# A change to a kernel

A Trainium2 kernel in Tile. Each change is traced through the code before it is run; then its result is given, and at the end why.

## The inputs

From the reference program:

~~~python
D_MODEL = 1024
BATCH = 1
SEQ = 256
DEPTH = 1
D_MIX = D_MODEL
POOL_WIDTH = D_MIX // 4
POOL_WINDOWS = (2, 4, 8, 16)
N_POOL_GROUPS = len(POOL_WINDOWS)
POOL_GROUP_DIM = POOL_WIDTH // N_POOL_GROUPS
SSD_WIDTH = D_MIX - POOL_WIDTH
SSD_HEAD_DIM = 64
SSD_HEADS = SSD_WIDTH // SSD_HEAD_DIM
SSD_GROUPS = 4
SSD_HEADS_PER_GROUP = SSD_HEADS // SSD_GROUPS
SSD_STATE = 128
SSD_CONV = 4
SSD_CHUNK = 128
SSD_CONV_DIM = SSD_WIDTH + 2 * SSD_GROUPS * SSD_STATE
IN_PROJ_DIM = POOL_WIDTH + SSD_WIDTH + SSD_CONV_DIM + SSD_HEADS
N_EXPERT_GROUPS = 4
EXPERTS_PER_GROUP = 8
N_EXPERTS = N_EXPERT_GROUPS * EXPERTS_PER_GROUP
TOP_K = 2
EXPERT_FF = 512
MOE_BLOCK = 128
NORM_EPS = 1e-6
MEM_LEN = 256
MLA_NOPE = 128
MLA_ROPE = 64
MLA_V = 128
MLA_HEADS = D_MODEL // MLA_V
MLA_KV_RANK = 256
GLA_HEADS = 4
GLA_DK = D_MODEL // 2 // GLA_HEADS
GLA_DV = D_MODEL // GLA_HEADS
GLA_GATE_RANK = 16
GLA_GATE_NORMALIZER = 16.0
GLA_CHUNK = 64
MEM_HEADS = 4
MEM_DQK = 64
N_BRANCHES = 3
def setup_inputs(seed=0):
    out = dict(first_inputs(seed))
    for name, value in second_inputs(seed + 1).items():
        if name != "x":
            out[name + "_2"] = value
    return out
def setup_inputs(seed=0):
    import zlib
    import numpy as np
    out = dict(_drawn_inputs(seed))
    spreads = {}
    factors = {'conv_b': 2.973,
     'b_group': 8.0,
     'b_router': 3.723,
     'g_mix_2': 3.92,
     'b_gate_2': 27.073,
     'g_ckv_2': 32.594,
     'g_q_nope_2': 35.291,
     'g_k_nope_2': 38.649,
     'g_q_rope_2': 53.38,
     'g_k_rope_2': 47.509,
     'b_gla_gate_2': 25.459,
     'g_gla_out_2': 72.471,
     'g_mem_2': 28.91,
     'g_q_mem_2': 28.091,
     'g_k_mem_2': 22.442,
     'g_ffn_2': 12.485}
    for name, (base, spread) in spreads.items():
        noise = np.random.default_rng([zlib.crc32(name.encode()), seed]).standard_normal(out[name].shape)
        drawn = base * np.exp(spread * noise) if base else spread * noise
        out[name] = __import__('jax').numpy.asarray(drawn.astype(out[name].dtype))
    for name, factor in factors.items():
        out[name] = (out[name] * factor).astype(out[name].dtype)
    return out
~~~

## The kernel

This version passes the check below. Parts that the changes do not touch are left out, as marked.

~~~python
from collections import deque
from contextlib import ExitStack
import numpy as np
import concourse.bass as bass
import concourse.tile as tile
from concourse import mybir
F32 = mybir.dt.float32
F32R = mybir.dt.float32r
I32 = mybir.dt.int32
AF = mybir.ActivationFunctionType
OP = mybir.AluOpType
AX = mybir.AxisListType
T = 256
D = 1024
# ... lines 15 to 17 left out
COLS = {}
# ... lines 19 to 37 left out
class Loader:
# ... lines 39 to 42 left out
    def add(self, *loads, xb=False, cond=False):
        for f in loads:
            self.ready.append([])
            self.plan.append((f, xb, cond, self.ready[-1]))
        self.pump()
    def pump(self):
        i = 0
        while i < len(self.plan) and self.free:
            f, xb, cond, got = self.plan[i]
            fit = [t for t in self.free if (xb or t.shape[1] == RING) and (not cond or t.name in self.written)]
            if not fit or (cond and not self.known):
# ... lines 54 to 56 left out
                continue
# ... lines 58 to 62 left out
            got.append(t)
    def next(self):
        return self.ready.popleft()[0]
# ... lines 66 to 71 left out
class Kern:
# ... lines 73 to 78 left out
    def name(self, s):
        self.uid += 1
        return f"{s}{self.uid}"
    def load(self, src, n):
        return lambda t: self.nc.sync.dma_start(out=t[:, :n], in_=src)
    def pst(self, tag):
        p = self.psmm if tag == "mm" and self.psmm else self.ps
        return p.tile([128, 512], F32, tag="bank", name=self.name(tag))
    def split(self, hi, lo, src, pool=False):
        self.nc.scalar.activation(hi, src, AF.Copy)
        if pool:
            self.nc.gpsimd.tensor_tensor(out=lo, in0=src, in1=hi.bitcast(F32), op=OP.subtract)
        else:
            self.nc.vector.tensor_tensor(out=lo, in0=src, in1=hi.bitcast(F32), op=OP.subtract)
# ... lines 93 to 95 left out
        return self.rsqrt(pool, v, n)
    def rsqrt(self, pool, v, n):
        nc = self.nc
        i = pool.tile([128, n], I32, tag=f"rq_i{n}", name=self.name("rqi"))
        nc.vector.tensor_scalar(i, v.bitcast(I32), 1, None, op0=OP.arith_shift_right)
        y = pool.tile([128, n], F32, tag=self.name("rqy"), bufs=1, name=self.name("rqy"))
        nc.vector.tensor_scalar(y.bitcast(I32), i, -1, 0x5F3759DF, op0=OP.mult, op1=OP.add)
        w = pool.tile([128, n], F32, tag=f"rq_w{n}", name=self.name("rqw"))
# ... lines 104 to 109 stand in the diff
        return y
    def col(self, name, i=0, n=1):
        o, _ = COLS[name]
        return self.pk[:, o + i:o + i + n]
    def row(self, name):
        o, w = ROWS[name]
        return self.rows[:, o:o + w]
    def keep(self, out, src, n, base, sign):
        self.nc.gpsimd.affine_select(out=out, in_=src, pattern=[[sign, n]], compare_op=OP.is_ge, fill=0.0,
                                     base=base, channel_multiplier=-sign)
    def unit(self, v, c0, w):
        k = v.shape[1]
        hi = self.sp.tile([128, 512], F32R, tag="whi", name=self.name("whi"))
        lo = self.sp.tile([128, 512], F32R, tag="wlo", name=self.name("wlo"))
        hv = hi[:, :k * w].rearrange("p (k n) -> p k n", n=w)
        lv = lo[:, :k * w].rearrange("p (k n) -> p k n", n=w)
# ... lines 126 to 130 left out
    def mm_feat(self, out, v, c0, w, xh, xl):
        nc = self.nc
        K = xh.shape[1]
# ... lines 134 to 140 left out
    def mm_tok(self, out, v, c0, w, xh, xl, start=True, stop=True):
        nc = self.nc
        K = xh.shape[1]
        for k in range(K):
            hv, lv = self.unit(v[:, k:k + 1], c0, w)
            f, l = start and k == 0, stop and k == K - 1
            for t in range(2):
                s = slice(t * 128, t * 128 + 128)
# ... lines 149 to 154 left out
    def pst2(self, tag, w):
        return [self.pst(tag)[:, :w] for _ in range(2)]
    def bcast_rows(self, y):
        p = self.pst("aux")
        for t in range(2):
            self.nc.tensor.matmul(p[:, t * 128:t * 128 + 128],
                                  y[:, t:t + 1].to_broadcast([128, 128]), self.ident,
                                  start=True, stop=True)
        return p
    def phase_a(self, lp, ctx):
        nc, tc, a, ld = self.nc, self.tc, self.a, self.ld
        sb = ctx.enter_context(tc.tile_pool(name="pa", bufs=1, side="right"))
        wk = ctx.enter_context(tc.tile_pool(name="pawk", bufs=1, side="right"))
# ... lines 168 to 178 left out
        for i, n in enumerate((524, 512, 512, 512, 512, 256)):
            ld.add(self.load(a["w_in"][:, off:off + 8 * n], 8 * n), xb=n <= 512)
            off += 8 * n
            if i == 0:
                nc.sync.dma_start(out=self.cst, in_=a["cst"])
                nc.sync.dma_start(out=self.rows, in_=a["rows"].to_broadcast([128, NROW]))
# ... lines 185 to 216 left out
        for t in range(2):
            nc.tensor.matmul(ss[:, t:t + 1], sq[:, 0, t * 128:t * 128 + 128], self.ones, start=True, stop=True)
        r1 = self.rsqrt_cols(wk, ss[:, 0:2], 2, 1.0 / D)
        mod = lp.tile([128, 48], F32, name="mod")
        adaps = {}
        def ada_part(p, q):
# ... lines 223 to 226 left out
            ch = ld.next()
# ... lines 228 to 231 left out
            for kk in range(nk):
                k = nk * q_ + kk
                for c in range(4):
                    self.last = nc.tensor.matmul(ps[32 * c:32 * c + 32, :],
                                                 sc[:, k:k + 1].to_broadcast([128, 32]),
# ... lines 237 to 244 left out
            else:
                nc.scalar.activation(st, ps, AF.Copy)
            tp = self.pst("aux")[:, :nb * 128]
            for j in range(nb):
                nc.tensor.transpose(tp[:, j * 128:j * 128 + 128], st[:, j * 128:j * 128 + 128],
                                    self.ident)
            m = p * 16 if p else 8 * (q == 1)
            o = COLS["b_ada"][0] + m
            nc.vector.tensor_tensor(
                out=mod[:, m:m + 4 * nb].rearrange("p (c j) -> p c j", j=nb),
# ... lines 255 to 262 left out
        nc.vector.tensor_tensor(out=xn, in0=xT,
                                in1=r1p[:, None, :T].to_broadcast([128, KT, T]), op=OP.mult)
        ada_part(0, 1)
        scp = lp.tile([128, 16], F32, name="scp")
        nc.vector.tensor_scalar(scp[:, 0:8], mod[:, 8:16], 1.0, None, op0=OP.add)
# ... lines 268 to 278 left out
        def conv(ps, blk, pool=False):
# ... lines 280 to 282 left out
            for s, j in ((1, 2), (2, 1), (3, 0)):
                if pool:
                    w = w1p.tile([128, T], F32, tag="cvt", name=self.name("cvw"))
                    nc.scalar.activation(w[:, s:], ps[:, :T - s], AF.Copy, scale=cw(j))
# ... lines 287 to 293 left out
        ch0 = ld.next()
# ... lines 295 to 303 left out
        for m in range(4):
            if m > 1:
                ada_part(0, m)
            if m == 3:
                hh = self.act.tile([128, KT, T], F32R, tag="hh", name="hh")
                hl = self.act.tile([128, KT, T], F32R, tag="hl", name="hl")
                for k in range(KT):
                    nc.vector.tensor_scalar(xn[:, k], xn[:, k], scp[:, k:k + 1], mod[:, k:k + 1],
                                            op0=OP.mult, op1=OP.add)
                    self.split(hh[:, k], hl[:, k], xn[:, k], pool=k % 3 == 2)
            nc.scalar.activation(xbc[:, 6 + m], feat(ch, 12 + 128 * m, h0h, h0l), AF.Copy)
# ... lines 315 to 327 left out
        for g, w in enumerate((2, 4, 8, 16)):
            nc.gpsimd.memset(band[:, g], 1.0 / w)
            nc.vector.reciprocal(band[:, g, 0:w], self.iota1[:, 0:w])
            for o, n in ((0, 256), (256, 128)):
# ... lines 332 to 334 left out
                nc.gpsimd.tensor_tensor(out=r[:, 0:128], in0=r[:, 0:128], in1=self.ident, op=OP.subtract)
        psr, psd = self.pst("mm"), self.pst("aux")
        for q in range(2):
            for o, c0, n in ((psr, 12, 512), (psd, 0, 12)):
                for i in range(4):
                    k = 4 * q + i
                    nc.tensor.matmul(o[32 * i:32 * i + 32, 0:n], mod[:, k:k + 1].to_broadcast([128, 32]),
                                     ch[:, k, c0:c0 + n], start=q == 0, stop=q == 1)
        shr = wk.tile([128, 524], F32, name="shr")
        nc.scalar.activation(shr[:, 0:512], psr, AF.Copy, scale=1.0 / 32)
        nc.vector.tensor_scalar(shr[:, 512:524], psd[:, 0:12], 1.0 / 32, None, op0=OP.mult)
        psh = self.pst("aux")
        for m in range(5):
            n = min(128, 524 - 128 * m)
            nc.tensor.matmul(psh[0:n, m:m + 1], shr[:, 128 * m:128 * m + n], self.ones, start=True, stop=True)
# ... lines 350 to 358 left out
        ch0 = ld.next()
# ... lines 360 to 363 left out
        for t in range(2):
            nc.tensor.transpose(ptd[:, t * 12:t * 12 + 12], dts[:, t * 128:t * 128 + 128],
                                self.ident[0:12, 0:12])
        sm = lambda n: s1p.tile([128, 24], F32, name=self.name(n))
        v = sm("dtv")
        nc.vector.tensor_tensor(out=v.rearrange("p (t h) -> p t h", h=12),
                                in0=ptd[:, 0:24].rearrange("p (t h) -> p t h", h=12),
                                in1=self.row("dt_bias")[:, None, :].to_broadcast([128, 2, 12]),
# ... lines 372 to 392 left out
        nc.vector.scalar_tensor_tensor(
            dta.rearrange("p (t h) -> p t h", h=12), dt.rearrange("p (t h) -> p t h", h=12), -1.0,
            ae[:, None, :].to_broadcast([128, 2, 12]), op0=OP.mult, op1=OP.mult)
# ... lines 396 to 402 left out
        for t in range(2):
            nc.tensor.transpose(pct[0:12, t * 128:t * 128 + 128], acs[:, t * 12:t * 12 + 12],
                                self.ident)
# ... lines 406 to 413 left out
        nc.vector.tensor_copy(sel, self.ident[0:12, 0:12])
# ... lines 415 to 422 left out
        for g in range(4):
            pc = self.pst("aux")
            nc.tensor.matmul(pc[:, 0:256], xbc[:, 6 + g, 0:128], xbc[:, 10 + g], start=True, stop=True)
            nc.tensor.matmul(pc[:, 256:384], xbc[:, 6 + g, 128:256], xbc[:, 10 + g, 128:256],
                             start=True, stop=True)
            nc.vector.tensor_tensor(out=cb[:, g], in0=pc[:, 0:384], in1=msk, op=OP.mult)
        xdt = s2p.tile([128, 2, 768], F32, name="xdt")
        def xblock(m, v, c0):
            conv(feat(v, c0), m)
            pt = self.pst("aux")
            for t in range(2):
                nc.tensor.transpose(pt[:, t * 128:t * 128 + 128],
                                    xbc[:, m, t * 128:t * 128 + 128], self.ident)
            nc.vector.tensor_tensor(
# ... lines 437 to 439 left out
                .to_broadcast([128, 2, 2, 64]), op=OP.mult)
        ch0 = ld.next()
# ... lines 442 to 447 left out
        ch0 = ld.next()
# ... lines 449 to 452 left out
        for t in range(2):
            nc.scalar.activation(u_tok[:, t], pu[t], AF.Copy)
# ... lines 455 to 460 left out
        def heads(b):
            ms = []
            for hi_ in range(2):
# ... lines 464 to 466 left out
                for i in range(2):
                    nc.tensor.matmul(pr[:, 0:384], sel[:, h:h + 1].to_broadcast([12, 128]),
                                     acsr[i], start=i == 0, stop=i == 1)
                sg = w1p.tile([128, 384], F32, tag="sg", name=self.name("sg"))
                nc.vector.tensor_scalar(sg[:, 0:256], pr[:, 0:256], acs[:, h:h + 1], 0.0,
                                        op0=OP.subtract, op1=OP.min)
                nc.vector.tensor_scalar(sg[:, 256:384], pr[:, 256:384], acs[:, 12 + h:13 + h], 0.0,
                                        op0=OP.subtract, op1=OP.min)
# ... lines 475 to 477 left out
                ms.append(m_)
# ... lines 479 to 497 left out
        z0, z1 = ld.next(), None
        for m in range(6):
# ... lines 500 to 504 left out
            elif m == 3:
                ld.give(z0)
                adas(7)
                z1 = ld.next()
# ... lines 509 to 526 left out
        for b in range(2):
# ... lines 528 to 535 left out
            nc.scalar.activation(pl_, pp[:, :256], AF.Copy)
# ... lines 537 to 539 left out
        for b in range(6):
            pb = self.pst("aux")
            for t in range(2):
                for q in range(2):
                    g = t * 4 + (2 * b + q) // 3
                    nc.tensor.matmul(pb[q * 64:q * 64 + 64, t * 128:t * 128 + 128],
                                     rg[:, g:g + 1].to_broadcast([128, 64]), self.ident,
# ... lines 547 to 553 left out
        nc.vector.tensor_scalar(scp[:, 8:16], mod[:, 32:40], 1.0, None, op0=OP.add)
        wr = self.col("wr", 0, 288).rearrange("p (k n) -> p k n", n=36)
        wrs = sb.tile([128, KT, 36], F32, name="wrs")
        nc.vector.tensor_tensor(out=wrs, in0=wr, in1=scp[:, 8:16, None].to_broadcast([128, KT, 36]), op=OP.mult)
        pb = self.pst("aux")
        for k in range(KT):
            nc.tensor.matmul(pb[:, 0:36], mod[:, 24 + k:25 + k].to_broadcast([128, 128]), wr[:, k],
# ... lines 561 to 570 left out
        for m in range(KT):
            if m % 4 == 0:
                ch0 = ld.next()
# ... lines 574 to 577 left out
            nc.vector.scalar_tensor_tensor(x1T[:, m], ps[:, :T], mod[:, 16 + m:17 + m],
# ... lines 579 to 588 left out
        for t in range(2):
            self.last = nc.tensor.matmul(ss[:, t:t + 1], sq1[:, t * 128:t * 128 + 128], self.ones, start=True,
                                         stop=True)
        self.r2 = r2 = self.rsqrt_cols(lp, ss[:, 0:2], 2, 1.0 / D)
        self.L = L = lp.tile([128, 2, 36], F32, name="L")
        for t in range(2):
            nc.vector.scalar_tensor_tensor(L[:, t], pl_[:, t * 36:t * 36 + 36], r2[:, t:t + 1], br,
                                           op0=OP.mult, op1=OP.add)
        self.x1T, self.mod, self.scp = x1T, mod, scp
    def routing(self, sb, wk):
        nc, tc = self.nc, self.tc
# ... lines 600 to 651 stand in the diff
            nc.tensor.matmul(pk[:, n:2 * n], self.onesq, M[:, 0], start=True, stop=False)
            self.rank = nc.tensor.matmul(pk[:, n:2 * n], self.stri, M[:, 1], start=False, stop=True)
            self.last = nc.vector.scalar_tensor_tensor(
# ... lines 655 to 673 stand in the diff
        MT = wk.tile([128, 512], F32, tag="hT", name="MT")[0:32, 0:T]
        nc.scalar.activation(MT, pm[0:32, 0:256], AF.Copy)
        ic = sb.tile([32, 2], F32, name="ic")
        nc.vector.tensor_copy(ic[:, 0:1], self.pidx[0:32])
        nc.vector.tensor_copy(ic[:, 1:2], pc[0:32, 0:1])
        kc = sb.tile([32, 1], F32, name="kc")
        nc.vector.scalar_tensor_tensor(kc, ic[:, 1:2], 32.0, ic[:, 0:1], op0=OP.mult, op1=OP.subtract)
        kr = sb.tile([32, 32], F32, name="kr")
        nc.vector.scalar_tensor_tensor(kr, pc[0:32, 32:64], 32.0, self.iota[0:32, 0:32], op0=OP.mult,
                                       op1=OP.subtract)
        nc.vector.tensor_scalar(kr, kr, kc, None, op0=OP.is_gt)
        rk = sb.tile([32, 1], F32, name="rk")
        nc.vector.tensor_reduce(rk, kr[:, 4:32], axis=AX.X, op=OP.add)
# ... lines 687 to 689 left out
        yield
# ... lines 691 to 700 left out
        yield
        ranks(self.R, Mp, 32)
        ov = sb.tile([1, 32], F32, name="ov")
        nc.vector.tensor_tensor(out=ov, in0=pm[0:1, 96:128], in1=self.slots, op=OP.subtract)
        o2 = sb.tile([1, 16], F32, name="o2")
        nc.vector.tensor_reduce(o2, ov.rearrange("p (a b) -> p a b", b=2), axis=AX.X, op=OP.max)
        nc.vector.tensor_scalar(self.idc[:, 64:80], o2, 0.0, None, op0=OP.max)
        nc.vector.tensor_reduce(ov[:, 0:1], ov, axis=AX.X, op=OP.max)
        nc.vector.tensor_scalar(self.idc[:, 80:81], ov[:, 0:1], 0.0, None, op0=OP.max)
        s1 = lambda n: sb.tile([128, 2], F32, name=self.name(n))
        ge = sb.tile([128, 2, 4], F32, name="ge")
        nc.vector.tensor_tensor(out=ge, in0=gl, in1=gm[:, :, None].to_broadcast([128, 2, 4]), op=OP.subtract)
# ... lines 713 to 723 stand in the diff
        nc.vector.tensor_scalar(q, q, 2.0, None, op0=OP.mult)
# ... lines 725 to 737 stand in the diff
            nc.tensor.transpose(pm[0:32, t * 128:t * 128 + 128], Gu[:, t], self.ident)
        GT = wk.tile([128, 512], F32, tag="hT", name="GT")[0:32, 0:T]
        nc.scalar.activation(GT, pm[0:32, 0:256], AF.Copy)
        yield
        pm = self.pst("aux")
        for t in range(2):
            nc.tensor.matmul(pm[:, t * 32:t * 32 + 32], GT[:, t * 128:t * 128 + 128], P, start=True, stop=True)
        nc.vector.tensor_copy(self.G.rearrange("p t e -> p (t e)"), pm[:, 0:64])
# ... lines 746 to 769 left out
    def moe_start(self):
        self.moe = [[self.psm.tile([128, 512], F32, name=f"moe{t}{h}") for h in range(2)] for t in range(2)]
        for h in range(2):
            for t in range(2):
                for j in range(4):
                    self.nc.tensor.matmul(self.moe[t][h][:, j * 128:j * 128 + 128],
                                          self.x1T[:, h * 4 + j, t * 128:t * 128 + 128], self.ident,
                                          start=j == 0, stop=False)
    def phase_b(self, ctx):
        nc, tc, a, ld = self.nc, self.tc, self.a, self.ld
        xb = ctx.enter_context(tc.tile_pool(name="xb3p", bufs=1, side="right", reuse_waits="tile"))
        self.short.append(xb.tile([128, 4096], F32, name="xb4"))
        ld.give(self.short[-1])
        wk = ctx.enter_context(tc.tile_pool(name="pbwk", bufs=2, side="right", reuse_waits="tile"))
        crt = ctx.enter_context(ExitStack())
        rt = self.routing(crt.enter_context(tc.tile_pool(name="rt", bufs=1, reuse_waits="tile")), wk)
        next(rt)
# ... lines 787 to 789 left out
        def gather(xs, oh):
            n = oh.shape[2]
            per = 512 // n
            for j in range(0, KT, per):
                p = pt()
                for i in range(per):
                    k = j + i
                    for q in range(4):
                        src = self.h2h if q < 2 else self.h2l
                        nc.tensor.matmul(p[:, i * n:i * n + n], src[:, q % 2, k * 128:k * 128 + 128],
                                         oh[:, q % 2], start=q == 0, stop=q == 3)
                for i in range(per):
                    k = j + i
                    o, q = xs[:, :, k], p[:, i * n:i * n + n].rearrange("p (m n) -> p m n", n=128)
                    if k % 2:
                        nc.vector.tensor_scalar(o, q, self.sc2[:, k:k + 1], self.sh2[:, k:k + 1],
                                                op0=OP.mult, op1=OP.add)
# ... lines 807 to 818 stand in the diff
                        for i in range(4):
                            if side[i] in w:
                                r = slice(i * 32, i * 32 + 32)
                                nc.tensor.matmul(q[r, :], x[:, k, r], w[side[i]][:, h * 512:h * 512 + 512],
# ... lines 823 to 830 stand in the diff
            for t in range(2):
                nc.tensor.transpose(tr[:, t * 128:t * 128 + 128], oh[:, t].bitcast(F32), self.ident)
            for t in range(2):
                nc.tensor.matmul(tr[:, 256:256 + m], oh[:, t].bitcast(F32), self.G[:, t, first:first + m],
                                 start=t == 0, stop=t == 1)
            S = wk.tile([128, 256], F32R, tag="S", bufs=1, name=self.name("S"))
            nc.scalar.activation(S, tr[:, 0:256], AF.Copy)
            gs = wk.tile([128, 1], F32, tag="gs", name=self.name("gs"))
# ... lines 839 to 841 left out
            hT = wk.tile([128, 512], F32, tag="hT", name=self.name("hT"))
            tr = pt()
            for j in range(2):
                r = slice(j * 256, j * 256 + 256)
# ... lines 846 to 848 left out
                for i in range(2):
                    q = slice(j * 256 + i * 128, j * 256 + i * 128 + 128)
                    nc.tensor.transpose(tr[:, q], g[:, q], self.ident)
                nc.scalar.activation(hT[:, r], tr[:, r], AF.Copy)
            y = [pt(), pt()]
            for f in range(4):
                for cs in turns:
                    w = {c: w2.get(f, c) for c in cs}
                    for h in range(2):
                        for i in range(4):
                            if side[i] in w:
                                r = slice(i * 32, i * 32 + 32)
                                nc.tensor.matmul(y[h][r, :], hT[:, f * 128 + i * 32:f * 128 + i * 32 + 32],
# ... lines 862 to 865 left out
            for h in range(2):
                Y = wk.tile([128, 512], F32, tag="Y", name=self.name("Y"))
                nc.vector.scalar_tensor_tensor(Y, y[h], gs, self.g2row[:, h * 512:h * 512 + 512],
# ... lines 869 to 871 left out
                self.split(yh, yl, Y)
# ... lines 873 to 876 left out
        def spans(slots):
            ends = np.cumsum(slots).tolist()
            return [slice(e - n, e) for e, n in zip(ends, slots)]
        def onehot(oh, R, first, slots, io):
            for c, (r, n) in enumerate(zip(spans(slots), io)):
                w = r.stop - r.start
                nc.vector.tensor_tensor(out=oh[:, :, r], in0=n[:, None, 0:w].to_broadcast([128, 2, w]),
                                        in1=R[:, :, first + c, None].to_broadcast([128, 2, w]), op=OP.is_equal)
        class Ahead:
            def __init__(w, m, count):
                w.m, w.left, w.bufs = m, count * m, []
            def get(w, k, c):
                j = k // 2 * w.m + c
                while len(w.bufs) <= j // 2:
                    w.bufs.append(ld.next())
# ... lines 892 to 896 left out
        class Late:
            def __init__(w, name, first):
                w.name, w.first = name, first
            def get(w, k, c):
                e = nc.values_load(self.idc[0:1, w.first + c:w.first + c + 1],
                                   engines=[mybir.EngineType.Pool], min_val=0, max_val=31)
                r = slice(k % 2 * 1024, k % 2 * 1024 + 1024)
                nc.gpsimd.dma_start(out=spare, in_=self.expert_chunk(w.name, e, k // 2)[:, r])
                return spare
            def done(w, i):
                pass
# ... lines 908 to 910 left out
        tops = [max(-(-max(most[2 * j + c] - cap[2 * j + c], 0) // 64) for c in range(2)) for j in range(16)]
        xs = self.x1T.rearrange("p (m j) n -> p m (j n)", m=2)
        spare = xs[:, 1]
        xs = xs.rearrange("p m (k n) -> p m k n", n=128)
        def more(first, b):
            oh = wk.tile([128, 2, 2, 128], F32R, tag="oh", name=self.name("oh"))[:, :, 0]
            io = wk.tile([128, 512], F32, tag="Y", name=self.name("io"))
            io = [io[:, 64 * c:64 * c + 64] for c in range(2)]
# ... lines 919 to 925 stand in the diff
                for j, top in enumerate(tops):
                    if not top:
                        continue
                    n = nc.values_load(self.idc[0:1, 64 + j:65 + j], engines=ENG, min_val=0, max_val=T)
                    with ExitStack() as nest:
                        for b in range(top):
                            nest.enter_context(tc.If(n > 64 * b))
# ... lines 933 to 938 stand in the diff
                next(mn)
# ... lines 940 to 952 stand in the diff
                    rt if p == 0 else None, (lambda: next(mn, None)) if p > N - 3 else None)
            if p == N - 2:
                next(mn)
            if p == 0:
                for _ in rt:
                    pass
                crt.close()
# ... lines 960 to 969 left out
    def split_scaled(self, hi, lo, p, g):
        nc = self.nc
        nc.scalar.activation(hi, p, AF.Copy, scale=g)
        nc.vector.scalar_tensor_tensor(lo, p, g, hi.bitcast(F32), op0=OP.mult, op1=OP.subtract)
    def mem_norm(self, buf, wk):
# ... lines 975 to 980 left out
        yield
        ss = self.pst("aux")
        for t in range(2):
            nc.tensor.matmul(ss[:, t:t + 1], sq[:, 0, t * 128:t * 128 + 128], self.ones, start=True, stop=True)
        r = self.rsqrt_cols(wk, ss[:, 0:2], 2, 1.0 / D)
        yield
# ... lines 987 to 990 left out
        yield
# ... lines 992 to 996 left out
    def head_norm_T(self, pool, dst, src, g):
# ... lines 998 to 1005 left out
        for t in range(2):
            nc.vector.tensor_tensor(out=v[:, t], in0=v[:, t],
                                    in1=r[:, t * 4:t * 4 + 4, None].to_broadcast([128, 4, 64]), op=OP.mult)
            nc.vector.tensor_tensor(out=v[:, t], in0=v[:, t],
                                    in1=g[:, None, :].to_broadcast([128, 4, 64]), op=OP.mult)
        p = self.pst("aux")
        for b in range(2):
            for t in range(2):
                o = b * 256 + t * 128
                nc.tensor.transpose(p[:, o:o + 128], src[:, t, b * 128:b * 128 + 128], self.ident)
        nc.vector.tensor_copy(dst.rearrange("p b n -> p (b n)"), p)
    def mem_kv(self, sb, wk):
# ... lines 1018 to 1020 left out
        for m in range(3):
            w = 512 if m else 256
            p = self.pst2("mm", w)
            ch = ld.next()
            v = self.chunk(ch, 8, w)
            for j in range(2):
                k = slice(j * 4, j * 4 + 4)
                self.mm_tok(p, v[:, k], 0, w, self.mh[:, k], self.ml[:, k], start=j == 0, stop=j == 1)
                if m == 1 and j == 0:
                    yield
            ld.give(ch)
            for t in range(2):
                o = self.vm[:, t, 512 * m - 512:512 * m] if m else kt[:, t]
                nc.scalar.activation(o, p[t], AF.Copy)
        self.lo_pool = 4
        self.head_norm_T(wk, self.kmT, kt, self.row("g_k_mem"))
    def to_T(self, src, evac):
        for j in range(4):
            p = self.pst("aux")
            for i in range(2):
                for t in range(2):
                    k = 2 * j + i
                    self.nc.tensor.transpose(p[:, i * 256 + t * 128:i * 256 + t * 128 + 128],
                                             src[:, t, k * 128:k * 128 + 128], self.ident)
            for i in range(2):
                evac(2 * j + i, p[:, i * 256:i * 256 + 256])
    def transition(self, sb, wk):
# ... lines 1048 to 1052 left out
        for h in range(2):
            for t in range(2):
                r = slice(h * 512, h * 512 + 512)
# ... lines 1056 to 1068 left out
        for t in range(2):
            nc.vector.tensor_scalar(dm[:, t], self.ident, r[:, 2 + t:3 + t], None, op0=OP.mult)
        yield
# ... lines 1072 to 1083 left out
    def phase_c(self, sb, wk):
# ... lines 1085 to 1093 left out
        class Chunk:
            def __init__(c, n, k=8):
                c.t = ld.next()
# ... lines 1097 to 1116 left out
        for t in range(2):
            nc.scalar.activation(ck[:, t], p[t], AF.Copy)
# ... lines 1119 to 1127 left out
        def compressed_T():
            p = self.pst("aux")
            for k in range(2):
                for t in range(2):
                    nc.tensor.transpose(p[:, k * 256 + t * 128:k * 256 + t * 128 + 128],
                                        ck[:, t, k * 128:k * 128 + 128], self.ident)
                self.split_scaled(ch_[:, k], cl_[:, k], p[:, k * 256:k * 256 + 256], self.col("g_ckv", k))
        def rope(t, dst, src, n, tb):
            f = lambda i: tb[:, t, i][:, None, :].to_broadcast([128, n, 32])
            u = w1(n * 32).rearrange("p (n d) -> p n d", d=32)
            for o, (i1, i2, op) in enumerate(((0, 1, OP.subtract), (2, 3, OP.add))):
# ... lines 1139 to 1142 left out
        def rope_gains(g):
            gv = g.rearrange("p (a d) -> p a d", a=2)
            tb = wk.tile([128, 2, 4, 32], F32, tag="rtb", bufs=1, name=self.name("rtb"))
            for i, (tr, a_) in enumerate(((0, 0), (1, 1), (1, 0), (0, 1))):
                nc.vector.tensor_tensor(out=tb[:, :, i], in0=self.cs[:, tr],
                                        in1=gv[:, None, a_].to_broadcast([128, 2, 32]), op=OP.mult)
            return tb
        kpT = sb.tile([128, T], F32, name="kpT")
        def rope_key():
# ... lines 1152 to 1157 left out
            for t in range(2):
                nc.tensor.transpose(p[:, t * 128:t * 128 + 128], kp[:, t].rearrange("p a b -> p (a b)"),
                                    self.ident)
# ... lines 1161 to 1177 left out
        nc.vector.scalar_tensor_tensor(z, z, 0.0, e, op0=OP.min, op1=OP.subtract)
        for m in range(4):
            nc.vector.tensor_tensor_scan(B[:, m], self.onerow, z[:, m], 0.0, op0=OP.mult, op1=OP.add)
            nc.scalar.activation(kt[:, m], feat(c.v, 16 + 128 * m), AF.Copy)
# ... lines 1182 to 1186 left out
        nc.vector.tensor_tensor(out=hr, in0=B[:, :, 0], in1=ref, op=OP.subtract)
# ... lines 1188 to 1190 left out
        for j in range(2):
            p = tok(512)
            for t in range(2):
                nc.scalar.activation(v[:, t, j * 512:j * 512 + 512], p[t], AF.Copy)
# ... lines 1195 to 1207 left out
        def head_squares(p, c, ss, o, d=128):
            for h in range(512 // d):
                r, acc = slice(h * d, h * d + d), ss[:, o + h:o + h + 1]
# ... lines 1211 to 1214 left out
        for j in range(4):
            p = self.pst2("mm", 512)
            self.mm_tok(p, c.v, 512 * j, 512, ch_, cl_)
            for t in range(2):
                o = kn if j < 2 else vv
                nc.scalar.activation(o[:, t, (j % 2) * 512:(j % 2) * 512 + 512], p[t], AF.Copy)
# ... lines 1221 to 1223 left out
        def nope_scale(src, ssq):
            r = self.rsqrt_cols(wk, ssq, 16, 1.0 / 128)
            for t in range(2):
                for h in range(8):
                    s_ = src[:, t, h * 128:h * 128 + 128]
                    nc.vector.tensor_scalar(s_, s_, r[:, t * 8 + h:t * 8 + h + 1], None, op0=OP.mult)
        def nope_T(dst, src, g):
            self.to_T(src, lambda k, p: nc.scalar.activation(dst[:, k], p, AF.Copy, scale=g))
# ... lines 1232 to 1237 left out
        def gla_scaled(h):
            kx, qx = w1(), w1()
            kqx.append((kx, qx))
            nc.vector.tensor_scalar(kx, B[:, h], ref[:, h:h + 1], -640.0, op0=OP.subtract, op1=OP.max)
            nc.scalar.activation(kx, kx, AF.Exp, scale=-1.0 / 16)
            nc.vector.tensor_tensor(out=kx, in0=kx, in1=kt[:, h], op=OP.mult)
            nc.vector.tensor_scalar(qx, B[:, h], ref[:, h:h + 1], 640.0, op0=OP.subtract, op1=OP.min)
            nc.scalar.activation(qx, qx, AF.Exp, scale=1.0 / 16)
            nc.vector.tensor_tensor(out=qx, in0=qx, in1=qt[:, h], op=OP.mult)
        def gla_scores(h):
# ... lines 1248 to 1252 left out
            nc.scalar.activation(AT[:, h, 128:256], p[:, 128:256], AF.Copy)
            nc.vector.tensor_tensor(out=AT[:, h, 256:384], in0=p[:, 256:384], in1=self.tri, op=OP.mult)
        for m in range(4):
            nc.scalar.activation(qt[:, m], feat(c.v, 128 * m), AF.Copy, scale=128.0 ** -0.5)
# ... lines 1257 to 1264 left out
        def nope_queries(j):
            p = tok(512)
            for t in range(2):
                nc.scalar.activation(qn[:, t, j * 512:j * 512 + 512], p[t], AF.Copy)
# ... lines 1269 to 1344 left out
        def latent_head(h):
# ... lines 1346 to 1351 left out
            s_ = w2(384)
# ... lines 1353 to 1439 left out
        sb = self.fp
# ... lines 1441 to 1462 left out
        nc.vector.tensor_reduce(s2, ss, axis=AX.X, op=OP.add)
# ... lines 1464 to 1469 left out
        m = self.gsb.tile([128, 1], F32, name="gm")
        nc.vector.tensor_reduce(m, hr, axis=AX.X, op=OP.max)
# ... lines 1472 to 1530 left out
        wk = self.fwk
# ... lines 1532 to 1580 left out
    def run(self, ctx):
        nc, tc, a = self.nc, self.tc, self.a
        cp = ctx.enter_context(tc.tile_pool(name="consts", bufs=1))
# ... lines 1584 to 1593 left out
        self.desc = cst[:, 24:32]
# ... lines 1595 to 1602 left out
        self.ident = cp.tile([128, 128], F32, name="ident")
# ... lines 1604 to 1607 left out
        self.ones = cp.tile([128, 1], F32, name="ones")
# ... lines 1609 to 1613 left out
        self.g2row = cp.tile([128, D], F32, name="g2row")
# ... lines 1615 to 1627 left out
        with ExitStack() as c:
            lp = c.enter_context(tc.tile_pool(name="lp", bufs=1, side="right"))
            with ExitStack() as c2:
                self.open_psmm(c2)
                self.sp = c2.enter_context(tc.tile_pool(name="spa", bufs=4, side="right"))
# ... lines 1633 to 1639 left out
            self.sp = ctx.enter_context(tc.tile_pool(name="spc", bufs=4, reuse_waits="tile"))
# ... lines 1641 to 1643 left out
            sb = cc.enter_context(tc.tile_pool(name="pc", bufs=1, reuse_waits="tile"))
            wk = cc.enter_context(tc.tile_pool(name="pcwk", bufs=1, reuse_waits="tile"))
# ... lines 1646 to 1678 left out
def layout(i):
# ... lines 1680 to 1704 left out
    desc = np.broadcast_to(np.arange(8, 0, -1).astype(np.float32), (128, 8))
# ... lines 1706 to 1731 left out
    assert tuple(w.shape[1] for w in w2s) == W2S
# ... lines 1733 to 1772 left out
~~~

## The check

Each version is built for the chip and then run in the instruction-level simulator with its race detector on. The run must end, and the outputs must be finite and agree with the reference within bounds. A version can fail by a data race, a semaphore race, a deadlock, NaN or inf, wrong values, a read of memory that it has not written, or a refusal by the build. The simulator fills memory that was never written with NaN and refuses most reads of bytes that still belong to an earlier tile. Tile gives a tile its slot at its first write; tiles of one tag take their slots in the order in which the code first writes them, while other ready work may be reordered; a deadlock over slots is found when the kernel is built.

## Change 1, to the kernel above

~~~diff
--- before.py
+++ after.py
@@ -104,6 +104,11 @@
         nc.vector.tensor_scalar(w, v, -0.5, None, op0=OP.mult)
         t = pool.tile([128, n], F32, tag=f"rq_t{n}", name=self.name("rqt"))
         for _ in range(3):
+            if n == 2:
+                for c in (slice(0, 1), slice(1, 2)):
+                    nc.vector.scalar_tensor_tensor(t[:, c], y[:, c], w[:, c], y[:, c], op0=OP.mult, op1=OP.mult)
+                nc.vector.scalar_tensor_tensor(y, t, 1.5, y, op0=OP.add, op1=OP.mult)
+                continue
             nc.vector.tensor_tensor(out=t, in0=y, in1=y, op=OP.mult)
             nc.vector.tensor_tensor(out=t, in0=t, in1=w, op=OP.mult)
             nc.vector.scalar_tensor_tensor(y, t, 1.5, y, op0=OP.add, op1=OP.mult)
@@ -600,52 +605,59 @@
         x1T, mod, scp, L, r2 = self.x1T, self.mod, self.scp, self.L, self.r2
         self.h2h = self.act.tile([128, 2, D], F32R, tag="hh", name="h2h")
         self.h2l = self.act.tile([128, 2, D], F32R, tag="hl", name="h2l")
-        for t in range(2):
-            for j in range(2):
+        lows = []
+        for j in range(2):
+            for t in range(2):
                 pt = self.pst("mm")
                 for i in range(4):
                     k = j * 4 + i
                     nc.tensor.transpose(pt[:, i * 128:i * 128 + 128], x1T[:, k, t * 128:t * 128 + 128],
                                         self.ident)
                 s_ = slice(j * 512, j * 512 + 512)
-                tm = wk.tile([128, 512], F32, tag="Y", name=self.name("tm"))
+                tm = wk.tile([128, 512], F32, tag="hT" if j else "Y", name=self.name("tm"))
                 nc.scalar.activation(tm, pt, AF.Copy, scale=r2[:, t:t + 1])
                 nc.scalar.activation(self.h2h[:, t, s_], pt, AF.Copy, scale=r2[:, t:t + 1])
-                nc.gpsimd.tensor_tensor(out=self.h2l[:, t, s_], in0=tm, in1=self.h2h[:, t, s_].bitcast(F32),
-                                        op=OP.subtract)
+                lows.append((self.h2l[:, t, s_], tm, self.h2h[:, t, s_]))
         with tc.issue_after(self.last.ins):
             self.moe_start()
+            for j in range(2):
+                p = self.pst("aux")
+                for i in range(4):
+                    nc.tensor.matmul(p[:, i * 128:i * 128 + 128],
+                                     mod[:, 40 + j * 4 + i:41 + j * 4 + i].to_broadcast([128, 128]),
+                                     self.ident, start=True, stop=True)
+                nc.scalar.activation(self.g2row[:, j * 512:j * 512 + 512], p, AF.Copy)
         gl, el = L[:, :, 0:4], L[:, :, 4:36].rearrange("p t (g e) -> p t g e", e=8)
-        def first_max(x, shape, d):
-            tile_ = lambda sh, n: sb.tile([128] + list(sh), F32, name=self.name(n))
-            n = shape[-1]
-            bc = lambda v: v[..., None].to_broadcast([128] + list(shape))
-            m = tile_(shape[:-1], "m")
+        def first_max(x, n, d):
+            tile_ = lambda sh, s: sb.tile([128, 2] + sh, F32, name=self.name(s))
+            bc = lambda v: v[:, :, None].to_broadcast([128, 2, n])
+            d = d[:, None, :].to_broadcast([128, 2, n])
+            m = tile_([], "m")
             nc.vector.tensor_reduce(m, x, axis=AX.X, op=OP.max)
-            o = tile_(shape, "oh")
+            o = tile_([n], "oh")
             nc.vector.tensor_tensor(out=o, in0=x, in1=bc(m), op=OP.is_equal)
             nc.vector.tensor_tensor(out=o, in0=o, in1=d, op=OP.mult)
-            k = tile_(shape[:-1], "k")
+            k = tile_([], "k")
             nc.vector.tensor_reduce(k, o, axis=AX.X, op=OP.max)
             nc.vector.tensor_tensor(out=o, in0=o, in1=bc(k), op=OP.is_equal)
             return o, m
-        d8 = self.desc[:, None, None, 0:8].to_broadcast([128, 2, 4, 8])
-        oh1, v1 = first_max(el, (2, 4, 8), d8)
-        wi2 = sb.tile([128, 2, 4, 8], F32, name="wi2")
-        nc.vector.scalar_tensor_tensor(wi2, oh1, -3.0e38, el, op0=OP.mult, op1=OP.add)
-        oh2, v2 = first_max(wi2, (2, 4, 8), d8)
-        ohg, gm = first_max(gl, (2, 4), self.desc[:, None, 4:8].to_broadcast([128, 2, 4]))
+        ohg, gm = first_max(gl, 4, self.desc[:, 4:8])
         ob = ohg[:, :, :, None].to_broadcast([128, 2, 4, 8])
+        eg = sb.tile([128, 2, 4, 8], F32, name="eg")
+        nc.vector.tensor_tensor(out=eg, in0=el, in1=ob, op=OP.mult)
+        e8 = sb.tile([128, 2, 8], F32, name="e8")
+        nc.vector.tensor_reduce(e8, eg.rearrange("p t g e -> p t e g"), axis=AX.X, op=OP.add)
+        oh1, v1 = first_max(e8, 8, self.desc)
+        nc.vector.scalar_tensor_tensor(e8, oh1, -3.0e38, e8, op0=OP.mult, op1=OP.add)
+        oh2, v2 = first_max(e8, 8, self.desc)
         M = sb.tile([128, 2, 32], F32, name="M")
         Mg = M.rearrange("p t (g e) -> p t g e", e=8)
-        nc.vector.tensor_tensor(out=Mg, in0=oh1, in1=oh2, op=OP.add)
-        nc.vector.tensor_tensor(out=Mg, in0=Mg, in1=ob, op=OP.mult)
-        pc = self.pst("aux")
-        for t in range(2):
-            nc.tensor.matmul(pc[0:32, 0:1], M[:, t], self.ones, start=t == 0, stop=t == 1)
-        for t in range(2):
-            nc.tensor.matmul(pc[0:32, 32:64], self.ones.to_broadcast([128, 32]), M[:, t], start=t == 0,
-                             stop=t == 1)
+        nc.vector.tensor_tensor(out=e8, in0=oh1, in1=oh2, op=OP.add)
+        found = nc.vector.tensor_tensor(out=Mg, in0=e8[:, :, None, :].to_broadcast([128, 2, 4, 8]), in1=ob,
+                                        op=OP.mult)
+        with tc.issue_after(found.ins):
+            for lo, tm, hi in lows[:2]:
+                nc.vector.tensor_tensor(out=lo, in0=tm, in1=hi.bitcast(F32), op=OP.subtract)
         def ranks(R, M, n):
             pk = self.pst("aux")
             nc.tensor.matmul(pk[:, 0:n], self.stri, M[:, 0], start=True, stop=True)
@@ -655,19 +667,20 @@
                 R, pk[:, 0:2 * n].rearrange("p (t e) -> p t e", e=n), 1.0, M, op0=OP.add, op1=OP.mult)
         self.R0 = sb.tile([128, 2, 4], F32, name="R0")
         ranks(self.R0, M[:, :, 0:4], 4)
-        for j in range(2):
-            p = self.pst("aux")
-            with tc.issue_after(self.rank.ins):
-                for i in range(4):
-                    nc.tensor.matmul(p[:, i * 128:i * 128 + 128],
-                                     mod[:, 40 + j * 4 + i:41 + j * 4 + i].to_broadcast([128, 128]),
-                                     self.ident, start=True, stop=True)
-            nc.scalar.activation(self.g2row[:, j * 512:j * 512 + 512], p, AF.Copy)
         behind = ExitStack()
         behind.enter_context(tc.issue_after(self.last.ins))
         nc.vector.tensor_copy(self.sh2, mod[:, 24:32])
         nc.vector.tensor_copy(self.sc2, scp[:, 8:16])
         yield
+        for lo, tm, hi in lows[2:]:
+            nc.vector.tensor_tensor(out=lo, in0=tm, in1=hi.bitcast(F32), op=OP.subtract)
+        yield
+        pc = self.pst("aux")
+        for t in range(2):
+            nc.tensor.matmul(pc[0:32, 0:1], M[:, t], self.ones, start=t == 0, stop=t == 1)
+        for t in range(2):
+            nc.tensor.matmul(pc[0:32, 32:64], self.ones.to_broadcast([128, 32]), M[:, t], start=t == 0,
+                             stop=t == 1)
         pm = self.pst("aux")
         for t in range(2):
             nc.tensor.transpose(pm[0:32, t * 128:t * 128 + 128], M[:, t], self.ident)
@@ -713,11 +726,8 @@
         nc.scalar.activation(ge, ge, AF.Exp)
         pg_ = s1("pg")
         nc.vector.tensor_reduce(pg_, ge, axis=AX.X, op=OP.add)
-        d12 = sb.tile([128, 2, 4], F32, name="d12")
-        nc.vector.tensor_tensor(out=d12, in0=v2, in1=v1, op=OP.subtract)
-        nc.vector.tensor_tensor(out=d12, in0=d12, in1=ohg, op=OP.mult)
         dv = s1("dv")
-        nc.vector.tensor_reduce(dv, d12, axis=AX.X, op=OP.add)
+        nc.vector.tensor_tensor(out=dv, in0=v2, in1=v1, op=OP.subtract)
         nc.scalar.activation(dv, dv, AF.Exp)
         q = s1("q")
         nc.vector.scalar_tensor_tensor(q, dv, 1.0, pg_, op0=OP.add, op1=OP.mult)
@@ -725,13 +735,14 @@
         nc.vector.reciprocal(q, q)
         q2 = s1("q2")
         nc.vector.tensor_tensor(out=q2, in0=q, in1=dv, op=OP.mult)
-        gt = wi2
+        gt = e8
         for t in range(2):
             nc.vector.tensor_scalar(gt[:, t], oh1[:, t], q[:, t:t + 1], None, op0=OP.mult)
             nc.vector.scalar_tensor_tensor(gt[:, t], oh2[:, t], q2[:, t:t + 1], gt[:, t],
                                            op0=OP.mult, op1=OP.add)
         Gu = self.G
-        nc.vector.tensor_tensor(out=Gu.rearrange("p t (g e) -> p t g e", e=8), in0=ob, in1=gt, op=OP.mult)
+        nc.vector.tensor_tensor(out=Gu.rearrange("p t (g e) -> p t g e", e=8),
+                                in0=gt[:, :, None, :].to_broadcast([128, 2, 4, 8]), in1=ob, op=OP.mult)
         yield
         pm = self.pst("aux")
         for t in range(2):
@@ -807,12 +818,15 @@
                     else:
                         nc.scalar.activation(o, q, AF.Identity, scale=self.sc2[:, k:k + 1],
                                              bias=self.sh2[:, k:k + 1])
+                yield
         def experts(first, x, oh, slots, w13, w2, last=False, step=None, between=None, turns=None):
             m = len(slots)
             side = [c for c in range(m) for _ in range(slots[c] // 32)]
             turns = turns or (tuple(range(m)),)
             pa, pb = pt(), pt()
             for k in range(KT):
+                if step:
+                    next(step, None)
                 for cs in turns:
                     w = {c: w13.get(k, c) for c in cs}
                     for h, q in ((0, pa), (1, pb)):
@@ -823,8 +837,6 @@
                                                  start=k == 0, stop=k == KT - 1)
                 if k % 2:
                     w13.done(k // 2)
-                if step and k > 1:
-                    next(step, None)
             if between:
                 between()
             tr = pt()
@@ -919,7 +931,8 @@
             for c in range(2):
                 nc.vector.tensor_scalar(io[c], self.iota1[:, 0:64], float(cap[first + c] + 64 * b), None, op0=OP.add)
             onehot(oh, self.R, first, (64, 64), io)
-            gather(xs[:, 0:1], oh)
+            for _ in gather(xs[:, 0:1], oh):
+                pass
             experts(first, xs[:, 0], oh, (64, 64), Late("w13", first), Late("w2", first), turns=((0,), (1,)))
         def overflow(anyone):
             with tc.If(anyone > 0):
@@ -933,6 +946,14 @@
                             more(2 * j, b)
         oh = None
         N = len(PASSES)
+        def first(rt):
+            next(ga)
+            next(rt)
+            for _ in ga:
+                yield
+                yield
+            yield
+            yield from rt
         for p, slots in enumerate(PASSES):
             if p == N - 2:
                 mn = self.mem_norm(ld.next(), wk)
@@ -940,13 +961,18 @@
             if p == N - 1:
                 self.fw = self.x1T.rearrange("p k n -> p (k n)")[:, D:]
                 nc.sync.dma_start(out=self.fw, in_=a["final_row"].to_broadcast([128, D]))
+            if p == 0:
+                rt = first(rt)
             if p % 2 == 0:
                 oh = wk.tile([128, 2, 2, 128], F32R, tag="oh", name=self.name("oh"))
                 both = range(p, min(p + 2, N))
                 for q in both:
                     onehot(oh[:, :, q - p], self.R if p else self.R0, FIRST[q], PASSES[q], [self.iota1] * 4)
                 n = len(both)
-                gather(xs[:, 0:n], oh[:, :, 0:n].rearrange("p t e s -> p t (e s)"))
+                ga = gather(xs[:, 0:n], oh[:, :, 0:n].rearrange("p t e s -> p t (e s)"))
+                if p:
+                    for _ in ga:
+                        pass
             q = p % 2
             m = len(slots)
             experts(FIRST[p], xs[:, q], oh[:, :, q], slots, Ahead(m, 4), Ahead(m, 2), p == N - 1,
~~~

### Trace

1. The diff, hunk by hunk.
 - `rsqrt`: for n == 2, each Newton step is two one-column `scalar_tensor_tensor` ops plus the old update.
 - `routing` head: the loops are swapped, `tm` uses tags "Y" (j=0) and "hT" (j=1), and the low parts move from GpSimd to VectorE through `lows`.
 - `g2row` matmuls move to sit beside `moe_start`, in "aux" banks.
 - `first_max` works on [128,2,n], and the chosen group is reduced into `e8` first.
 - `pc` and the second half of `lows` move behind new yields.
 - Gates: `dv` is computed directly, `gt = e8`, and `Gu` is broadcast from it.
 - `gather` becomes a generator. `experts` calls `next(step, None)` at the head of every k. A wrapper `first(rt)` interleaves `ga` and `rt`.

2. `rsqrt`. t[:,c] = (y*w[:,c])*y with a [128,1] fp32 scalar equals y·y·w, and w is -0.5v. Then y = (t+1.5)*y. Both columns are written before `t` is read. The algebra is unchanged, and all operands start at partition 0.

3. Do the `tm` slots block? `wk` has bufs=2. "Y" takes (j0,t0) and (j0,t1); "hT" takes (j1,t0) and (j1,t1). `lows[:2]` frees "Y" after `found`. The next "hT" tile is `MT`, whose first write is traced after `lows[2:]`. Every reader that frees a slot is traced before the next tile of its tag, so the order has no cycle.

4. Low parts on VectorE: `in0=tm, in1=hi.bitcast(F32)` and an F32R output is the same form that `split` uses, with all tensors in SBUF. `lows[:2]` fills columns 0:512 of `h2l` and `lows[2:]` fills 512:1024.

5. `g2row`: it reads `mod[:, 40:48]`. Phase A already reads `mod[:, 32:40]`, and `m = p * 16` with 4*nb columns puts part 2 at 32 upward, inside phase A. The ACT evacuation comes after the matmuls by data dependence. Some ada lines are left out, but the old code read the same columns at this stage.

6. Top-2 arithmetic. `eg = el*ob` leaves eight values and zeros. The reduction over g of [128,2,8,4] gives `e8` [128,2,8], an exact sum of one value and zeros. `v1` lives in its own tile, so the in-place masking of `e8` does not change it. `e8 = oh1+oh2`, broadcast over g and multiplied by `ob`, gives the old M. `dv = v2-v1` matches the old masked sum. Output and inputs have at most three free dims. Later `gt[:, t]` is [128,8], matching `oh1[:, t]`. Values agree.

7. Gather groups for p = 0. n = 2*128 = 256, so `per = 2` and j = 0, 2, 4, 6. The `yield` stands at the j level, giving four yields. The wrapper's trips are driven by k in `experts`:
 - k=0: `next(ga)` traces chunks 0,1; `next(rt)` traces `lows[2:]` and stops at the second yield; the loop then takes chunks 2,3 and yields.
 - k=1: the second `yield`.
 - k=2: chunks 4,5. k=3: the second `yield`.
 - k=4: chunks 6,7. k=5: the second `yield`.
 - k=6: `ga` ends and the bare `yield` is met.
 - k=7: `yield from rt` runs one stage of routing.
 Is `x[:, k]` always written before its matmul? Chunk 4 is written at trip k=2 and chunk 6 at k=4. Chunks 4..7 need `h2l` columns from 512, traced at k=0. This order holds.

8. PSUM. First writes in order are P0, P1, pa, pb, P2, P3, then `pc` and `pm`. Each gather bank is read by VectorE/ScalarE evacuations traced straight after it. `pc`+`pm` beside pa, pb is the same peak as before, where `pc` was held across. The pool size is left out, but the peak does not grow.

9. How far has routing got when `experts` leaves its k loop? The routing stages after the `lows[2:]` yield are:
 - A: `pc`, `pm`, `MT`, up to `rk`, yield.
 - B: the left-out lines, yield.
 - C: `ranks(self.R...)`, gates, `Gu`, yield.
 - D: transposes of `Gu`, `GT`, yield.
 - E: `nc.vector.tensor_copy(self.G.rearrange(...), pm[:, 0:64])`.
 The old code called `next(step, None)` for k = 2..7, six times, so A to E were all traced inside the loop. The new code makes eight calls, of which seven are spent in step 7, so only stage A is traced, at k=7.

10. Who reads what B to E produce? Straight after the k loop, `between` is None for p = 0 (it needs `p > N - 3`), then `tr = pt()`, the transposes, and `nc.tensor.matmul(tr[:, 256:256 + m], oh[:, t].bitcast(F32), self.G[:, t, first:first + m], ...)`. The line numbers close up here: the hunk covers 823 to 830 and the printed loop follows at once, so no hidden call to `step` stands between. The drain `for _ in rt: pass` is after `experts` returns. So the read of `self.G` is traced before both printed writes of it, the `Gu` product in C and the copy in E.

11. Can scheduling mend this? Dependencies follow trace order: a later write is a write after read and must wait for this matmul. The earlier read has no producer. The allocation of `self.G` is in left-out lines, and no printed line fills it earlier. The uses of the name before the matmul in the print are `Gu = self.G`, itself in C, and the copy in E. Even an unseen initial fill would give wrong gates for the first pass.

12. Outside routing `self.R` is read first at p = 2, after the drain, and p = 0 uses `R0`. The `crt.close()` also follows the drain. Only `self.G` is early.

13. Weighing. The arithmetic, tags and gather order hold. The certain fault on every schedule is the first pass reading `self.G` while routing has run only to stage A. The forecast is a read of never-written memory, met in pass 0's gate matmul. Wrong values would need an unseen earlier fill.

Verdict before the run: it reads memory that it has not written, or goes out of bounds (chance of passing: 5 in 100).

### Result

The version read memory that it had not written, or went out of bounds.

~~~text
RuntimeError: Attempt to read data for sbuf tensor G_83 (id: 20) accessed memory that's uninitialized
~~~

## Trying a fix

Steps 9 and 10 found it: `G_83` is `self.G`, read by pass 0's gate matmul while routing has reached only stage A. A repair must trace every stage before `tr = pt()`. The `between` hook stands exactly there and needs no count of yields.

~~~diff
--- before.py
+++ after.py
@@ -977,5 +977,6 @@
             m = len(slots)
             experts(FIRST[p], xs[:, q], oh[:, :, q], slots, Ahead(m, 4), Ahead(m, 2), p == N - 1,
-                    rt if p == 0 else None, (lambda: next(mn, None)) if p > N - 3 else None)
+                    rt if p == 0 else None,
+                    (lambda: deque(rt, 0)) if p == 0 else (lambda: next(mn, None)) if p > N - 3 else None)
             if p == N - 2:
                 next(mn)
~~~

For p == 0 the hook now runs all remaining routing stages, so both writes of `self.G` precede the matmul's read; the later drain finds nothing and `crt.close()` stays valid. The stages still run beside pa and pb, as the old loop ran them, so the bank peak should hold. The risk lies in the left-out end of routing, which may now be traced earlier, and in a second fault that the refused read hid. Chance of passing: 85 in 100.

The patched version passed the check.

The run confirms that draining `rt` in `between` closes the early read of `self.G`. It tests no hunk of change 1 alone, and the patched version was not run on a chip. The patch cures the fault and keeps all of change 1. It asks for more than a repair must: only the stages up to the copy into `self.G` have to be traced, and only before the gate matmul that reads `self.G`, not all stages before `tr = pt()`. Where the original traced the routing stages inside pass 0's k loop, the patched version traces stages B to E between that loop and the transposes. The empty yields in `first(rt)` are another place to mend, since routing could advance there.

## Why change 1 failed

The deciding rule is generator order in the code, together with the simulator's refusal of unwritten bytes. Tile takes dependencies from trace order, so writes traced later can only wait for the early read. The original kernel was protected by six calls, k=2 to 7, of which the first five trace the printed routing stages through the copy into `self.G`, if the left-out lines hold no further yield. A chip would be harmed too (not run): the gate matmul would read whatever bytes `G` holds. That its result feeds the gate column `gs` is inferred, as the lines that fill `gs` are left out.

The trace in hindsight. The forecast was right. Steps 7, 9 and 10 decided it, and they hold. Step 1 is loose in one place, without effect on the forecast: `routing` gains one yield, which `pc` stands behind, while `lows[2:]` stands behind the old one. Step 5 rested partly on left-out ada lines for `mod[:, 40:48]`, step 8 on an unprinted PSUM pool size, and step 9's stage B on left-out lines. Step 11 left open an unseen earlier fill of `self.G`; the message rules it out. The patched version keeps every other part of change 1 and passed the check as a whole. That shows no fault in the simulator from `g2row`, the low parts, the `tm` tags or the PSUM slots, with routing drained before the gate matmul, though none of these was tested alone.

To carry over. When a change interleaves generators driven by a fixed number of `next` calls, count the calls against the yields and check that the stage writing each tensor is traced before its first reader, whether that reader stands inside the loop or after it.
